# Scheduling of the final normalisation and output stores, and pacing of the next layer's adaptive-modulation weight loads

A Trainium2 kernel in Tile, reviewed for correctness before it was run.

## The reference

~~~python
import math
import jax, jax.numpy as jnp
from jax import lax
import numpy as np
D_MODEL = 1024
BATCH = 1
SEQ = 1024
DEPTH = 2
DEC_BATCH = 8
DEC_SEQ = 1
PAST_LEN = 8192
PAGE_SIZE = 128
H_RET = 4
RET_DK = 128
RET_DV = 128
RET_W = H_RET * RET_DV
RET_CHUNK = 128
GM_GROUPS = 4
GM_CH = 128
GM_W = GM_GROUPS * GM_CH
GMLP_CHUNK = 128
MIX_W = RET_W + GM_W
IN_W = 4 * RET_W + 2 * GM_W
D_FF = 2048
CONV_W = 3
ROPE_BASE = 10000.0
EPS = 1e-6
kernel_name = "hybrid_retention_gmlp_convffn_step"
def rmsnorm(x, g):
    xf = x.astype(jnp.float32)
    r = lax.rsqrt(jnp.mean(xf * xf, axis=-1, keepdims=True) + EPS)
    return (xf * r).astype(x.dtype) * g
def modulate(h, shift, scale):
    return h * (1.0 + scale[:, None, :]) + shift[:, None, :]
def rope(x, pos):
    half = x.shape[-1] // 2
    freqs = jnp.exp(-math.log(ROPE_BASE) * jnp.arange(half, dtype=jnp.float32) / half)
    ang = pos.astype(jnp.float32)[:, None] * freqs[None, :]
    cos = jnp.cos(ang)[None, :, None, :]
    sin = jnp.sin(ang)[None, :, None, :]
    xf = x.astype(jnp.float32)
    x1, x2 = xf[..., :half], xf[..., half:]
    return jnp.concatenate([x1 * cos - x2 * sin, x1 * sin + x2 * cos], axis=-1)
def retention(q, k, v, s0):
    B, L, H, _ = q.shape
    C = RET_CHUNK if L % RET_CHUNK == 0 else L
    n = L // C
    lg = jnp.log1p(-jnp.exp2(-5.0 - jnp.arange(H, dtype=jnp.float32)))
    i = jnp.arange(C, dtype=jnp.float32)
    diff = i[:, None] - i[None, :]
    dmask = jnp.where(diff[None] >= 0.0,
                      jnp.exp(jnp.maximum(diff, 0.0)[None] * lg[:, None, None]), 0.0)
    q_dec = jnp.exp((i[:, None] + 1.0) * lg[None, :])
    k_dec = jnp.exp((C - 1.0 - i)[:, None] * lg[None, :])
    chunk_dec = jnp.exp(C * lg)
    def to_chunks(t):
        return t.reshape(B, n, C, H, t.shape[-1]).swapaxes(0, 1)
    def step(S, inp):
        qc, kc, vc = inp
        att = jnp.einsum('bihd,bjhd->bhij', qc, kc) * dmask[None]
        o = (jnp.einsum('bhij,bjhe->bihe', att, vc)
             + jnp.einsum('bihd,bhde->bihe', qc, S) * q_dec[None, :, :, None])
        S = (chunk_dec[None, :, None, None] * S
             + jnp.einsum('bjhd,bjhe->bhde', kc * k_dec[None, :, :, None], vc))
        return S, o
    S, o = lax.scan(step, s0, (to_chunks(q), to_chunks(k), to_chunks(v)))
    return o.swapaxes(0, 1).reshape(B, L, H, -1), S
def chunk_gmlp(u, v, w_s, b_s, ln_g):
    B, L, _ = u.shape
    vg = v.reshape(B, L, GM_GROUPS, GM_CH).astype(jnp.float32)
    mu = jnp.mean(vg, axis=-1, keepdims=True)
    var = jnp.mean(jnp.square(vg - mu), axis=-1, keepdims=True)
    vn = (vg - mu) * lax.rsqrt(var + EPS) * ln_g.astype(jnp.float32).reshape(GM_GROUPS, GM_CH)
    C = GMLP_CHUNK if L % GMLP_CHUNK == 0 else L
    n = L // C
    mask = jnp.tril(jnp.ones((C, C), dtype=bool))
    W = jnp.where(mask[None], w_s[:, :C, :C].astype(jnp.float32), 0.0)
    s = (jnp.einsum('gij,bnjgc->bnigc', W, vn.reshape(B, n, C, GM_GROUPS, GM_CH))
         + b_s[:, :C].astype(jnp.float32).T[None, None, :, :, None])
    out = u.astype(jnp.float32) * s.reshape(B, L, GM_W)
    return out.astype(u.dtype), vn.reshape(B, L, GM_W).astype(u.dtype)
def causal_dwconv(a, buf, w, b):
    L = a.shape[1]
    full = jnp.concatenate([buf.astype(a.dtype), a], axis=1)
    out = b + sum(full[:, t:t + L, :] * w[t] for t in range(CONV_W))
    return out, full[:, -(CONV_W - 1):, :]
def layer(x, c, pos, s_ret, conv_buf, w_ada, b_ada, g_mix, w_in, ret_gn_gain, gmlp_ln_gain,
          w_s, b_s, w_out, g_ffn, w_up, conv_w, conv_b, w_down):
    B, L, _ = x.shape
    mod = jax.nn.silu(c) @ w_ada + b_ada
    sh1, sc1, gt1, sh2, sc2, gt2 = jnp.split(mod, 6, axis=-1)
    h = modulate(rmsnorm(x, g_mix), sh1, sc1)
    p = h @ w_in
    q, k, v, g, u, vv = jnp.split(p, [RET_W, 2 * RET_W, 3 * RET_W, 4 * RET_W, 4 * RET_W + GM_W], axis=-1)
    q = rope(q.reshape(B, L, H_RET, RET_DK), pos)
    k = rope(k.reshape(B, L, H_RET, RET_DK), pos) * (RET_DK ** -0.5)
    v = v.reshape(B, L, H_RET, RET_DV).astype(jnp.float32)
    o, s_new = retention(q, k, v, s_ret.astype(jnp.float32))
    mu = jnp.mean(o, axis=-1, keepdims=True)
    var = jnp.mean(jnp.square(o - mu), axis=-1, keepdims=True)
    o = (o - mu) * lax.rsqrt(var + EPS) * ret_gn_gain.astype(jnp.float32).reshape(H_RET, RET_DV)
    o_ret = (jax.nn.silu(g.astype(jnp.float32)) * o.reshape(B, L, RET_W)).astype(x.dtype)
    o_gm, v_rows = chunk_gmlp(jax.nn.gelu(u), jax.nn.gelu(vv), w_s, b_s, gmlp_ln_gain)
    mix = jnp.concatenate([o_ret, o_gm], axis=-1) @ w_out
    x = x + gt1[:, None, :] * mix
    h2 = modulate(rmsnorm(x, g_ffn), sh2, sc2)
    a, buf_new = causal_dwconv(h2 @ w_up, conv_buf, conv_w, conv_b)
    f = jax.nn.silu(a[..., :D_FF]) * a[..., D_FF:]
    x = x + gt2[:, None, :] * (f @ w_down)
    return x, s_new.astype(s_ret.dtype), buf_new, v_rows
def setup_inputs(seed: int = 0) -> dict:
    key = jax.random.key(seed)
    ks = jax.random.split(key, 24)
    def nrm(k, shape, s):
        return jax.random.normal(k, shape, jnp.float32) * s
    D = D_MODEL
    return {
        "x_prompt": nrm(ks[0], (BATCH, SEQ, D), 1.0),
        "x_sample": nrm(ks[1], (DEC_BATCH, DEC_SEQ, D), 1.0),
        "state_ret": nrm(ks[2], (DEPTH, DEC_BATCH, H_RET, RET_DK, RET_DV), 0.5),
        "state_conv": nrm(ks[3], (DEPTH, DEC_BATCH, CONV_W - 1, 2 * D_FF), 1.0),
        "c_prompt": nrm(ks[4], (BATCH, D), 1.0),
        "c_sample": nrm(ks[5], (DEC_BATCH, D), 1.0),
        "w_ada": nrm(ks[6], (DEPTH, D, 6 * D), D ** -0.5),
        "b_ada": nrm(ks[7], (DEPTH, 6 * D), 0.01),
        "g_mix": 1.0 + nrm(ks[8], (DEPTH, D), 0.01),
        "w_in": nrm(ks[9], (DEPTH, D, IN_W), D ** -0.5),
        "ret_gn_gain": 1.0 + nrm(ks[10], (DEPTH, RET_W), 0.01),
        "gmlp_ln_gain": 1.0 + nrm(ks[11], (DEPTH, GM_W), 0.01),
        "w_s": nrm(ks[12], (DEPTH, GM_GROUPS, GMLP_CHUNK, GMLP_CHUNK), GMLP_CHUNK ** -0.5),
        "b_s": 1.0 + nrm(ks[13], (DEPTH, GM_GROUPS, GMLP_CHUNK), 0.1),
        "w_out": nrm(ks[14], (DEPTH, MIX_W, D), MIX_W ** -0.5),
        "g_ffn": 1.0 + nrm(ks[15], (DEPTH, D), 0.01),
        "w_up": nrm(ks[16], (DEPTH, D, 2 * D_FF), D ** -0.5),
        "conv_w": nrm(ks[17], (DEPTH, CONV_W, 2 * D_FF), CONV_W ** -0.5),
        "conv_b": nrm(ks[18], (DEPTH, 2 * D_FF), 0.01),
        "w_down": nrm(ks[19], (DEPTH, D_FF, D), D_FF ** -0.5),
        "g_final": 1.0 + nrm(ks[20], (D,), 0.01),
    }
def reference(x_prompt, x_sample, state_ret, state_conv, c_prompt, c_sample, w_ada, b_ada, g_mix,
              w_in, ret_gn_gain, gmlp_ln_gain, w_s, b_s, w_out, g_ffn, w_up, conv_w, conv_b,
              w_down, g_final):
    pos_p = jnp.arange(SEQ, dtype=jnp.int32)
    pos_s = PAST_LEN + jnp.arange(DEC_SEQ, dtype=jnp.int32)
    nb = x_prompt.shape[0]
    xp, xs = x_prompt, x_sample
    ret_p, conv_p, ret_s, conv_s, v_s = [], [], [], [], []
    for l in range(DEPTH):
        params = (w_ada[l], b_ada[l], g_mix[l], w_in[l], ret_gn_gain[l], gmlp_ln_gain[l], w_s[l],
                  b_s[l], w_out[l], g_ffn[l], w_up[l], conv_w[l], conv_b[l], w_down[l])
        s0 = jnp.zeros((nb, H_RET, RET_DK, RET_DV), jnp.float32)
        b0 = jnp.zeros((nb, CONV_W - 1, 2 * D_FF), xp.dtype)
        xp, sp, bp, _ = layer(xp, c_prompt, pos_p, s0, b0, *params)
        xs, ss, bs, vs = layer(xs, c_sample, pos_s, state_ret[l], state_conv[l], *params)
        ret_p.append(sp); conv_p.append(bp); ret_s.append(ss); conv_s.append(bs); v_s.append(vs)
    y_prompt = rmsnorm(xp, g_final)
    y_sample = rmsnorm(xs, g_final)
    new_ret_prompt = jnp.stack(ret_p)
    new_conv_prompt = jnp.stack(conv_p)
    new_ret_sample = jnp.stack(ret_s)
    new_conv_sample = jnp.stack(conv_s)
    new_gmlp_v_sample = jnp.stack(v_s)
    return (y_prompt, y_sample, new_ret_prompt, new_conv_prompt, new_ret_sample, new_conv_sample, new_gmlp_v_sample)
_drawn_inputs = setup_inputs
def setup_inputs(seed=0):
    import zlib
    import numpy as np
    out = dict(_drawn_inputs(seed))
    spreads = {}
    factors = {'g_mix': 5.33,
     'ret_gn_gain': 8.0,
     'gmlp_ln_gain': 5.633,
     'g_ffn': 5.493,
     'conv_b': 7.856,
     'g_final': 5.91}
    for name, (base, spread) in spreads.items():
        noise = np.random.default_rng([zlib.crc32(name.encode()), seed]).standard_normal(out[name].shape)
        drawn = base * np.exp(spread * noise) if base else spread * noise
        out[name] = __import__('jax').numpy.asarray(drawn.astype(out[name].dtype))
    for name, factor in factors.items():
        out[name] = (out[name] * factor).astype(out[name].dtype)
    return out
~~~

## The kernel before

This version passed the check below.

Parts that the change does not touch are left out, as marked.

~~~python
from contextlib import ExitStack
import concourse.bass as bass
import concourse.tile as tile
from concourse import mybir
from concourse._compat import with_exitstack
F32 = mybir.dt.float32
F32R = mybir.dt.float32r
I32 = mybir.dt.int32
ACTF = mybir.ActivationFunctionType
ALU = mybir.AluOpType
AX = mybir.AxisListType
DEPTH = 2
D = 1024
SEQ = 1024
NB = 8
T = SEQ + NB
CW = 344
NC3 = 3
KT = 8
DFF = 2048
EPS = 1e-6
PAST = 8192
SLOT = T + 2
NSLOT = 23
QW = CW // 4
RS = 64.0 / 9.0
GAMMA = [1.0 - 2.0 ** (-5.0 - h) for h in range(4)]
P_GMIX, P_GFFN, P_GN, P_LN, P_CW, P_CB, P_ADA, P_W00, P_B0, NPAR = 0, 8, 16, 20, 24, 120, 152, 200, 204, 208
OUT_GROUPS = ((0, 1, 4), (5, 2), (3, 6, 7))
DOWN_GROUPS = ((0, 1), (2, 3), (4, 5), (6, 7), (8, 9, 10), (11, 12), (13, 14, 15))
DOWN_AFTER = {2: 0, 4: 1, 6: 2, 8: 3, 11: 4, 15: 5}
GROUPS3 = ((0, 1, 2), (3, 4, 5), (6, 7))
ORDER = (2, 0, 1)
RAW = 2
BUDGET = 2
ADA = (1, 0, 2, 3, 4, 5)
KB = 1.31
class Task:
    def __init__(self, gen, after, prio):
        self.gen, self.after, self.prio = gen, after, prio
        self.ready, self.done = 0, False
class Side:
    def __init__(self):
        self.q, self.now = [], 0
    def add(self, gen, after=(), prio=1):
        t = Task(gen, tuple(after), prio)
        i = 0
# ... lines 48 to 73 left out
):
    nc = tc.nc
    cp = ctx.enter_context(tc.tile_pool(name="const", bufs=1))
    lp = ctx.enter_context(tc.tile_pool(name="layer", bufs=1))
    tp = ctx.enter_context(tc.tile_pool(name="slots", bufs=NSLOT))
    sp = ctx.enter_context(tc.tile_pool(name="small", bufs=2))
    pb = ctx.enter_context(tc.tile_pool(name="pbank", bufs=8, space=bass.MemoryType.PSUM))
    dp = ctx.enter_context(tc.tile_pool(name="dram", bufs=2, space=bass.MemoryType.DRAM))
    side = Side()
    count = [0]
    def slot(name, dt=F32):
        count[0] += 1
        return tp.tile([128, SLOT], dt, tag="t", name=f"{name}_{count[0]}")
    def bank(name):
        count[0] += 1
        return pb.tile([128, 512], F32, tag="bank", name=f"{name}_{count[0]}")
# ... lines 90 to 93 left out
    def small(shape, name, bufs=2):
        count[0] += 1
        return sp.tile(shape, F32, tag=name, name=f"{name}_{count[0]}", bufs=bufs)
    def v3(t, off=0):
        return t[:, off:off + T].rearrange("p (c n) -> p c n", c=NC3)
    ident = cp.tile([128, 128], F32, name="ident")
    ones_m = cp.tile([128, 32], F32, name="ones_m")
    qms = [cp.tile([128, 8, 32], F32, name=f"qm{i}") for i in range(1)]
    tri = cp.tile([128, 128], F32, name="tri")
    dec = cp.tile([128, 16], F32, name="dec")
    pars = cp.tile([128, DEPTH, NPAR], F32, name="pars")
    gf = cp.tile([128, 8], F32, name="gf")
    X = cp.tile([128, KT, T], F32, name="X")
    XS = cp.tile([128, KT, NB], F32, name="XS")
    ACS = cp.tile([128, KT, NB], F32, name="ACS")
    Hh = cp.tile([128, KT, T + 2], F32R, name="Hh")
    Hl = cp.tile([128, KT, T + 2], F32R, name="Hl")
    Hhf = Hh.bitcast(F32)
    vrows = cp.tile([128, DEPTH, 4, NB], F32, name="vrows")
    craw = slot("craw")[:, 0:256].rearrange("p (k b) -> p k b", k=KT)
    scond = cp.tile([128, KT, 32], F32, name="scond")
    pieces, units = [], []
    for l in range(DEPTH):
# ... lines 117 to 119 left out
        def head(h):
            return [w_in[l, m] for m in (8 + h, 4 + h, h, 12 + h)]
        def group(g):
            return [w_in[l, 20 + g], w_in[l, 16 + g]]
        def rows(w, groups):
# ... lines 125 to 152 left out
    class Weights:
        def __init__(self):
            self.raw, self.split = {}, {}
            self.issued = self.started = self.done = self.n = self.unit = 0
        def issue(self, upto):
            while self.issued < min(upto, len(pieces)):
                t = slot("raw")
# ... lines 160 to 178 left out
        def prepare(self):
            if self.started == self.done:
                self.high()
            self.low()
        def ahead(self):
            if self.done < self.started:
                self.low()
# ... lines 186 to 203 left out
    W = Weights()
    def mm3(out, whi, wlo, rhi, rlo, start, stop):
        nc.tensor.matmul(out, whi, rhi, start=start, stop=False)
        nc.tensor.matmul(out, whi, rlo, start=False, stop=False)
        nc.tensor.matmul(out, wlo, rhi, start=False, stop=stop)
    def chunk(c, last=0):
        n = CW + (last if c == NC3 - 1 else 0)
        return n, slice(c * CW, c * CW + n)
    def cols(c):
        return slice(c * CW, (c + 1) * CW)
    def unit(evac, R):
        u = W.get()
        a, b = None, small([128, 1], "wb", 4)
        for c in range(NC3):
            n, s = chunk(c, 2)
            ps = big()
            for k in range(KT):
                hi, lo = W.tile(u, k)
# ... lines 222 to 234 left out
    def joint(evacs, norms, order, ready, R):
        u = W.get()
        ab = [(slot("row"), small([128, 1], "wb", 4)) for _ in evacs]
        for o, c in enumerate(order):
            n, s = chunk(c, 2)
            for i, (a, b) in enumerate(ab):
                ready(c, i)
                ps = big()
                for k in range(KT):
                    hi, lo = W.tile(u, i * 8 + k)
                    mm3(ps[:, 0:n], hi, lo, Hh[:, k, s], Hl[:, k, s], k == 0, k == KT - 1)
                    side.tick(KB / 3)
                nc.scalar.activation(out=a[:, cols(c)], in_=ps[:, 0:CW], func=ACTF.Copy)
                if c == NC3 - 1:
                    nc.scalar.activation(out=b, in_=ps[:, CW:CW + 1], func=ACTF.Copy)
                if (o, i) in ((1, 1), (2, 0)):
                    W.ahead()
        side.drain(*norms)
        for e, (a, b) in zip(evacs, ab):
            nc.vector.tensor_tensor(out=a[:, 0:T], in0=a[:, 0:T], in1=R[:, 0:T], op=ALU.mult)
            e((a, b))
    def partial(acts, gt, first):
        u = W.get(lazy=1)
        K = len(acts)
        for m in range(KT):
            i = 0
            for c in range(NC3):
                ps = big()
                for k, (ah, al) in enumerate(acts):
                    hi, lo = W.tile(u, m * K + k)
                    mm3(ps[:, 0:CW], hi, lo, ah[:, cols(c)], al[:, cols(c)], k == 0, k == K - 1)
                    i += 1
                    if i % 3 == 0 and i < NC3 * K:
                        side.tick(KB)
                x = X[:, m, cols(c)]
                nc.vector.scalar_tensor_tensor(
                    out=x, in0=ps[:, 0:CW], scalar=gt[:, m, 0:1], in1=x, op0=ALU.mult, op1=ALU.add)
            if first:
                nc.vector.tensor_copy(ACS[:, m], ps[:, CW - NB:CW])
            else:
                nc.vector.tensor_tensor(out=ACS[:, m], in0=ps[:, CW - NB:CW], in1=ACS[:, m], op=ALU.add)
            if m < 2 and W.done < u[-1] + 1:
                W.prepare()
            elif m >= 3:
                W.ahead()
            side.tick(KB)
    def rsqrt(x, y, t):
        tt, stt = nc.vector.tensor_tensor, nc.vector.scalar_tensor_tensor
# ... lines 283 to 291 left out
        stt(out=y, in0=t, scalar=5.0, in1=y, op0=ALU.add, op1=ALU.mult)
    def squares(c, ms, hold, add=True):
        n = CW if c < 2 else CW - NB
        t = v3(slot("sq"))
        o, x = t[:, 0:len(ms), 0:n], X[:, ms[0]:ms[-1] + 1, c * CW:c * CW + n]
        nc.scalar.activation(out=o, in_=x, func=ACTF.Square)
        hold.append(t)
        if add and len(hold) == 2:
            a, b = hold
            nc.vector.tensor_tensor(out=a[:, :, 0:n], in0=a[:, :, 0:n], in1=b[:, :, 0:n], op=ALU.add)
    def add_squares(c, hold, gate=None):
        n = CW if c < 2 else CW - NB
        a, _, d = hold
        tt = nc.vector.tensor_tensor
        tt(out=a[:, 0:2, 0:n], in0=a[:, 0:2, 0:n], in1=d[:, 0:2, 0:n], op=ALU.add)
        if c == 2:
            if gate is not None:
                g = small([128, KT, NB], "gs")
                tt(out=g, in0=ACS, in1=gate[:, :, 1:9], op=ALU.mult)
                tt(out=XS, in0=XS, in1=g, op=ALU.add)
            q = small([128, KT, NB], "gs")
            nc.scalar.activation(out=q, in_=XS, func=ACTF.Square)
            for j, ms in enumerate(((0, 1, 2), (3, 4, 5), (6, 7))):
                nc.vector.tensor_reduce(
                    out=a[:, j, n:CW], in_=q[:, ms[0]:ms[-1] + 1].rearrange("p m b -> p b m"), axis=AX.X, op=ALU.add)
        return [a[:, 0], a[:, 1], a[:, 2]]
    def inv_rms(rows):
        ps = sps()
        for i, a in enumerate(rows):
            for j in range(4):
                nc.tensor.matmul(
                    ps[32 * j:32 * j + 32, 0:QW], ones_m, a[:, j * QW:(j + 1) * QW], start=(i == 0),
                    stop=(i == len(rows) - 1), tile_position=(0, 32 * j))
        w = small([128, 3, QW], "rw", 1)
        nc.vector.tensor_scalar(
            out=w[:, 0], in0=ps[:, 0:QW], scalar1=EPS * RS, scalar2=None, op0=ALU.add)
        rsqrt(w[:, 0], w[:, 1], w[:, 2])
        return w[:, 1]
    def spread(w, js=range(4)):
        r = sps()
        for j in js:
            nc.tensor.matmul(
                r[:, j * QW:(j + 1) * QW], ident[:, 32 * j:32 * j + 1].to_broadcast([128, 128]), w,
                start=True, stop=True)
        return r
    def to_dram(w):
        rd = dp.tile([4, QW], F32, tag="rd", name=f"rd{count[0]}")
        nc.gpsimd.dma_start(out=rd, in_=w[0:128:32])
        return rd
    def from_dram(o, rd):
        nc.sync.dma_start(out=o, in_=rd.rearrange("j n -> (j n)")[0:o.shape[1]].partition_broadcast(128))
    def columns(B):
        b, t = B[:, :, 0:1].to_broadcast([128, KT, 2]), slice(T, T + 2)
        nc.scalar.activation(out=Hh[:, :, t], in_=b, func=ACTF.Copy)
        nc.vector.tensor_tensor(out=Hl[:, :, t], in0=b, in1=Hhf[:, :, t], op=ALU.subtract)
    def scaled(c, ms, A, late):
        n = CW if c < 2 else CW - NB
        s = slice(c * CW, c * CW + n)
        for m in ms:
            a, x = A[:, m, 0:1], X[:, m, s]
            nc.scalar.activation(out=Hh[:, m, s], in_=x, func=ACTF.Copy, scale=a)
            late.append(lambda x=x, a=a, m=m: nc.vector.scalar_tensor_tensor(
                out=Hl[:, m, s], in0=x, scalar=a, in1=Hhf[:, m, s], op0=ALU.mult, op1=ALU.subtract))
    def norm(c, hold, R, A, B, gate=None, dma=True, wait=0):
        n = CW if c < 2 else CW - NB
        if wait:
            yield wait
        rows = add_squares(c, hold, gate)
        yield 6.5 if wait else 4
        w = inv_rms(rows)
        yield 4
        if dma:
            rd = to_dram(w)
        if c == 2 or not dma:
            r = spread(w, (3,) if dma else range(4))
        yield 1
        o = R[:, c * CW:c * CW + n]
        if dma:
            from_dram(o, rd)
        else:
            nc.scalar.activation(out=o, in_=r[:, 0:n], func=ACTF.Copy)
        if c == 2:
            q = small([128, KT, NB], "gs")
            ss = slice(SEQ, T)
            rb = r[:, CW - NB:CW].unsqueeze(1).to_broadcast([128, KT, NB])
            nc.vector.tensor_tensor(out=q, in0=XS, in1=rb, op=ALU.mult)
            nc.vector.tensor_tensor(out=q, in0=q, in1=A[:, :, 1:9], op=ALU.mult)
            nc.vector.tensor_tensor(out=q, in0=q, in1=B[:, :, 1:9], op=ALU.add)
            nc.scalar.activation(out=Hh[:, :, ss], in_=q, func=ACTF.Copy)
            nc.vector.tensor_tensor(out=Hl[:, :, ss], in0=q, in1=Hhf[:, :, ss], op=ALU.subtract)
    def norm_out(c, hold, xg, g, out, gate=None):
        n = CW if c < 2 else CW - NB
        s = slice(c * CW, c * CW + n)
        last = c == ORDER[-1]
        if last:
            rows = [t[:, j] for t, ms in zip(hold, GROUPS3) for j in range(len(ms))]
        else:
            rows = add_squares(c, hold, gate)
            yield 4
        w = inv_rms(rows)
        yield 3.5
        r = spread(w)
        rs = slot("rs")[:, 0:CW]
        nc.scalar.activation(out=rs, in_=r[:, 0:CW], func=ACTF.Copy)
        for ms in GROUPS3:
            if ms[0] == 0:
                t = xg
                for j, m in enumerate(ms):
                    nc.gpsimd.tensor_tensor(out=t[:, j, 0:n], in0=t[:, j, 0:n], in1=rs[:, 0:n], op=ALU.mult)
            else:
                t = v3(slot("nt"))
                for j, m in enumerate(ms):
                    nc.vector.scalar_tensor_tensor(
                        out=t[:, j, 0:n], in0=X[:, m, s], scalar=g[:, m:m + 1], in1=r[:, 0:n],
                        op0=ALU.mult, op1=ALU.mult)
            q = nc.scalar if last and ms[0] == 0 else nc.sync
            q.dma_start(out=out[:, ms[0]:ms[-1] + 1, s], in_=t[:, 0:len(ms), 0:n])
            if ms[0] == 0 and c == 2:
                q = small([128, KT, NB], "gs")
                rb = r[:, CW - NB:CW].unsqueeze(1).to_broadcast([128, KT, NB])
                nc.vector.tensor_tensor(out=q, in0=XS, in1=rb, op=ALU.mult)
                nc.gpsimd.tensor_tensor(
                    out=q, in0=q, in1=g.unsqueeze(2).to_broadcast([128, KT, NB]), op=ALU.mult)
                nc.sync.dma_start(out=out[:, :, SEQ:T], in_=q)
            if not last:
                yield 1
    def rows_scale():
        R = slot("R")
        nc.gpsimd.memset(R[:, SEQ:T], 1.0)
        return R
    def final_partial(acts, gt, A, B=None, out=None):
        u = W.get(lazy=1)
        K = len(acts)
        norms = []
        R = None
        if out is None:
            R = rows_scale()
            columns(B)
        for o, c in enumerate(ORDER):
            n = CW if c < 2 else CW - NB
            s = slice(c * CW, (c + 1) * CW)
            hold, late = [], []
            for ms in GROUPS3:
                pss = {}
                mk = [(m, k) for m in ms for k in range(K)]
                if o == 0 and ms[0] == 0:
                    mk.sort(key=lambda q: q[1])
                for i, (m, k) in enumerate(mk):
                    hi, lo = W.tile(u, m * K + k)
                    if k == 0:
                        pss[m] = big()
                    ps = pss[m]
                    mm3(ps[:, 0:CW], hi, lo, acts[k][0][:, s], acts[k][1][:, s], k == 0, k == K - 1)
                    if k == K - 1:
                        xs = X[:, m, c * CW:c * CW + n]
                        nc.vector.scalar_tensor_tensor(
                            out=xs, in0=ps[:, 0:n], scalar=gt[:, m, 0:1], in1=xs, op0=ALU.mult, op1=ALU.add)
                        if c == 2:
                            nc.vector.tensor_tensor(out=ACS[:, m], in0=ps[:, n:CW], in1=ACS[:, m], op=ALU.add)
                    if i % K == K - 1 and i < len(mk) - 1:
                        side.tick(K * KB / 3)
                while late:
                    late.pop(0)()
                if out is None:
                    scaled(c, ms, A, late)
                squares(c, ms, hold, out is None or o < 2)
                if o == 0 and ms[0] == 0:
                    W[u[-1]]
                if o >= 1 and out is None:
                    W.ahead()
                side.tick(K * KB / 3)
            while late:
                late.pop(0)()
            gate = gt if c == 2 else None
            if out is not None:
                xg = v3(slot("xg"))
                for j, m in enumerate(GROUPS3[0]):
                    nc.scalar.activation(
                        out=xg[:, j, 0:n], in_=X[:, m, c * CW:c * CW + n], func=ACTF.Copy, scale=A[:, m:m + 1])
            norms.append(side.add(
                norm(c, hold, R, A, B, gate, wait=(0, 9, 5)[o]) if out is None else norm_out(c, hold, xg, A, out, gate),
                after=norms[-1:] if out is None and o < 2 else (), prio=0))
        return R, norms
    class Ada:
        def __init__(self, l, mod):
            self.l, self.mod, self.raw, self.i = l, mod, {}, 0
        def issue(self, upto):
            while self.i < min(upto, 48):
                t = slot("ada")
                nc.sync.dma_start(out=t[:, 0:1024], in_=w_ada[self.l, ADA[self.i // 8], self.i % 8])
                self.raw[self.i] = t
                self.i += 1
        def part(self, p, ahead, by=2):
            mod = self.mod
            first = ADA.index(p) * 8
            self.issue(first + by)
            yield 2
            ps = sps()
            for k0 in range(0, KT, by):
                self.issue(first + min(k0 + by + ahead, KT))
                for k in range(k0, k0 + by):
                    w = self.raw.pop(first + k)
                    for j in range(4):
                        nc.tensor.matmul(
                            ps[32 * j:32 * j + 32, 0:256], scond[:, k, :], w[:, j * 256:(j + 1) * 256],
                            start=(k == 0), stop=(k == KT - 1), tile_position=(0, 32 * j))
                yield 3
            t = small([128, 256], "adat", 1)
            nc.scalar.activation(out=t, in_=ps[:, 0:256], func=ACTF.Copy)
            yield 4.5
            ps = sps()
            for n in range(2):
                nc.tensor.transpose(ps[:, n * 128:(n + 1) * 128], t[:, n * 128:(n + 1) * 128], ident)
            src = ps[:, 0:256].rearrange("p (n j b) -> p j n b", n=2, j=4)[:, :, :, 0:9]
            bias = pars[:, self.l, P_ADA + p * 8:P_ADA + (p + 1) * 8].rearrange("p (j n) -> p j n", n=2)
            nc.vector.tensor_tensor(
                out=mod[p].rearrange("p (j n) b -> p j n b", n=2), in0=src,
                in1=bias.unsqueeze(3).to_broadcast([128, 4, 2, 9]), op=ALU.add)
            if p in (0, 3):
                sh = mod[p]
                nc.vector.tensor_tensor(
                    out=sh[:, :, 1:9], in0=sh[:, :, 1:9], in1=sh[:, :, 0:1].to_broadcast([128, 8, 8]),
                    op=ALU.subtract)
            if p in (1, 4):
                g0 = P_GMIX if p == 1 else P_GFFN
                gb = pars[:, self.l, g0:g0 + 8].unsqueeze(2).to_broadcast([128, 8, 9])
                nc.vector.scalar_tensor_tensor(
                    out=mod[p], in0=mod[p], scalar=1.0, in1=gb, op0=ALU.add, op1=ALU.mult)
    mod = cp.tile([128, 7, 8, 9], F32, name="mod")
    mods = [[mod[:, p if p < 5 else 5 + l] for p in range(6)] for l in range(DEPTH)]
    adas = [Ada(l, mods[l]) for l in range(DEPTH)]
    def col(l, c):
        return pars[:, l, c:c + 1]
    def halves(src, evac):
        pss = [sps(), sps()]
        for q in range(8):
            nc.tensor.transpose(
                pss[q // 4][:, q % 4 * 128:(q % 4 + 1) * 128], src[:, q * 128:(q + 1) * 128], ident)
        for hf, ps in enumerate(pss):
            evac(hf, ps)
    def row_norm(rows, extra, y, qd=None):
        st, mv = small([128, 9, 6], "st"), small([128, 9, 2], "mv")
        f, x, t = [small([128, 9], nm) for nm in ("fac", "facx", "fact")]
        parts = [rows[:, q * 128:(q + 1) * 128] for q in range(8)] + [extra]
        for q, r in enumerate(parts):
            nc.vector.bn_stats(out=st[:, q], in_=r)
        yield y[0]
        for q in range(9):
            nc.vector.bn_aggr(out=mv[:, q], in_=st[:, q])
        k = 0 if qd is None else 8
        nc.vector.tensor_scalar(
            out=x[:, k:9], in0=mv[:, k:9, 1], scalar1=RS, scalar2=EPS * RS, op0=ALU.mult, op1=ALU.add)
        if qd is not None:
            nc.vector.tensor_scalar(
                out=x[:, 0:8], in0=mv[:, 0:8, 1], scalar1=qd[0], scalar2=EPS * RS, op0=ALU.mult, op1=ALU.add)
        rsqrt(x, f, t)
        if qd is not None:
            nc.vector.tensor_scalar(out=f[:, 0:8], in0=f[:, 0:8], scalar1=qd[1], scalar2=None, op0=ALU.mult)
        yield y[1]
        for q, r in enumerate(parts):
            nc.vector.tensor_scalar(
                out=r, in0=r, scalar1=mv[:, q, 0:1], scalar2=f[:, q:q + 1], op0=ALU.subtract, op1=ALU.mult)
    class Head:
# ... lines 555 to 569 left out
        def evac_v(self, ps):
            self.v, b = ps
            nc.scalar.activation(out=self.v[:, 0:T], in_=self.v[:, 0:T], func=ACTF.Identity, bias=b)
            self.tasks.append(side.add(self.task_v()))
        def evac_k(self, ps):
            self.k = self.rope_evac(ps, "k")
            self.tasks.append(side.add(self.task_k(self.sw), after=self.tasks))
        def evac_q(self, ps):
            self.q = self.rope_evac(ps, "q")
            self.tasks.append(side.add(self.task_q(self.sw), after=self.tasks))
        def evac_g(self, ps):
            self.g, b = ps
            nc.scalar.activation(out=self.g[:, 0:T], in_=self.g[:, 0:T], func=ACTF.Silu, bias=b)
            self.tasks.append(side.add(self.task_o(), after=self.tasks))
        def evacs(self):
            return [self.evac_v, self.evac_k, self.evac_q, self.evac_g]
        def task_v(self):
# ... lines 587 to 590 left out
            ps = sps()
            nc.tensor.transpose(ps[0:8, 0:128], self.v[:, SEQ:T], ident)
            halves(self.v, ev)
            vs = small([8, 128], "tok")
            nc.scalar.activation(out=vs, in_=ps[0:8, 0:128], func=ACTF.Copy, scale=128.0 ** -0.5)
            yield 1
            vd = dp.tile([8, 128], F32, tag="vd", name=f"vd{self.l}{self.h}")
            nc.gpsimd.dma_start(out=vd, in_=vs)
            self.S0 = slot("S0")
            nc.gpsimd.dma_start(
                out=self.S0[:, 0:1024].rearrange("p (b e) -> p b e", b=8), in_=s_ret[self.l, self.h])
            yield 5.5
            self.vb = slot("vb")
            nc.sync.dma_start(
                out=self.vb[:, 0:1024], in_=vd.rearrange("b e -> (b e)").partition_broadcast(128))
        def task_k(self, sw):
# ... lines 607 to 617 left out
            vb8 = vb.rearrange("p (b e) -> p b e", b=8)
            nc.gpsimd.tensor_tensor(
                out=vb8, in0=vb8, in1=self.k[:, SEQ:T].unsqueeze(2).to_broadcast([128, 8, 128]), op=ALU.mult)
            self.S = slot("S")
            S = self.S[:, 0:1024].rearrange("p (c e) -> p c e", c=8)
            pss = [sps(), sps()]
            for q in range(8):
                t = slice(q * 128, (q + 1) * 128)
                nc.tensor.matmul(
                    pss[q // 4][:, q % 4 * 128:(q % 4 + 1) * 128], kt[:, t], self.vt[:, t], start=True, stop=True)
            for hf, ps in enumerate(pss):
                for q in range(4):
                    c = hf * 4 + q
                    kv = ps[:, q * 128:(q + 1) * 128]
                    if c == 0:
                        nc.vector.tensor_copy(S[:, 0], kv)
                    else:
                        nc.vector.scalar_tensor_tensor(
                            out=S[:, c], in0=S[:, c - 1], scalar=GAMMA[h] ** 128, in1=kv, op0=ALU.mult, op1=ALU.add)
# ... lines 637 to 756 left out
    class Ffn:
# ... lines 758 to 785 left out
        def evac_a(self, ps, p):
            ac = self.conv(ps, p)
            def rest():
                yield 3
                self.c1 = yield from self.taps(ac, p)
                nc.scalar.activation(out=self.c1[:, 0:T], in_=self.c1[:, 0:T], func=ACTF.Silu)
            self.first = side.add(rest())
        def evac_b(self, ps, p):
            ac = self.conv(ps, 16 + p)
            def rest():
                yield 3.5
                c1, c2 = self.c1, (yield from self.taps(ac, 16 + p))
# ... lines 798 to 808 left out
    with tc.manual_schedule():
# ... lines 810 to 819 left out
        nc.scalar.activation(out=scond, in_=craw, func=ACTF.Silu)
        def load_x(c, ms=slice(0, KT)):
            s = slice(c * CW, (c + 1) * CW)
            nc.sync.dma_start(out=X[:, ms, s], in_=xT[:, ms, s])
        A, B = mods[0][1], mods[0][0]
# ... lines 825 to 830 left out
        R = rows_scale()
# ... lines 832 to 848 left out
        def warm(n):
            for _ in range(n):
                nc.tensor.matmul(wps, wm[:, 0:128], wm[:, 0:512], start=True, stop=True)
        warm(4)
        chunk_squares(0)
        W.prepare()
        W.prepare()
        steps(ns[0])
        scale = adas[0].part(1, 8, 1)
        for n in (4, 2, 2, 2, 2, 2, 2, 2, 3, 0):
            next(scale, None)
            warm(n)
        steps(scale)
        warm(6)
        W.issue(3)
        adas[0].issue(16)
        shift = adas[0].part(0, 8)
        u = list(W.get())
        ab = [(slot("row"), small([128, 1], "wb", 4)) for _ in range(2)]
        operands(0)
        operands(1)
# ... lines 870 to 873 left out
        def first(c, i, between=None):
# ... lines 875 to 877 left out
            for k in range(KT):
                if between is not None:
                    between(k)
                hi, lo = W.tile(u, i * 8 + k)
                mm3(ps[:, 0:n], hi, lo, Hh[:, k, s], Hl[:, k, s], k == 0, k == KT - 1)
            nc.scalar.activation(out=a[:, cols(c)], in_=ps[:, 0:CW], func=ACTF.Copy)
            if c == NC3 - 1:
                nc.scalar.activation(out=b, in_=ps[:, CW:CW + 1], func=ACTF.Copy)
        first(0, 0)
        first(0, 1)
        operands(2)
        first(1, 0)
        first(1, 1)
        steps(ns[2])
        ab.append((slot("row"), small([128, 1], "wb", 4)))
        first(0, 2)
        steps(shift, 5)
        steps(ns[2])
        steps(ns[0])
        def meanwhile(k):
            if k == 3:
# ... lines 899 to 902 left out
                steps(ns[1])
        first(1, 2, meanwhile)
        steps(ns[0])
        W.high()
        first(2, 0)
        steps(ns[0])
        steps(ns[1])
        W.low()
        first(2, 1)
        steps(ns[1], 2)
        def scaled_rows(i):
# ... lines 914 to 916 left out
        for l in range(DEPTH):
            mod = mods[l]
            gt1, gt2 = mod[2], mod[5]
            cos, sin = slot("cos"), slot("sin")
            nc.sync.dma_start(out=cos[:, 0:T], in_=rope[0])
            nc.sync.dma_start(out=sin[:, 0:T], in_=rope[1])
            wst = lp.tile([128, 4, 128], F32, tag="la", name=f"wst{l}")
            bsb = lp.tile([128, 4, 128], F32, tag="lb", name=f"bsb{l}")
            nc.sync.dma_start(out=wst, in_=wsT[l])
            nc.sync.dma_start(out=bsb, in_=bs[l].partition_broadcast(128))
            heads = [Head(l, h, R, cos, sin) for h in range(4)]
            grps = [Group(l, g, R, wst, bsb) for g in range(4)]
# ... lines 929 to 931 left out
            def mixes(ks):
                objs = [(heads + grps)[k] for k in ks]
                side.drain(*[o.tasks[-1] for o in objs])
                return [tuple(t[:, 0:T] for t in o.mix) for o in objs]
            ev = heads[0].evacs()
            if l == 0:
                ev[0](scaled_rows(0))
                ev[1](scaled_rows(1))
                first(2, 2, lambda k: side.tick(KB / 3))
                ev[2](scaled_rows(2))
                del ev[:3]
            else:
                joint(ev[:2], norms, ORDER, lambda c, i: side.drain(norms[0]), R)
                del ev[:2]
            nc.gpsimd.affine_select(
                out=wst, in_=wst, pattern=[[0, 4], [1, 128]], channel_multiplier=-1, base=0,
                compare_op=ALU.is_ge, fill=0.0)
            ada_t = {}
            if l == 0:
                for p in range(2, 6):
                    ada_t[p] = side.add(adas[0].part(p, 2), after=list(ada_t.values())[-1:], prio=2)
            run_units(ev)
            run_units(heads[1].evacs())
            run_units(grps[0].evacs())
            run_units(grps[1].evacs())
            if l == 0:
                side.drain(ada_t[2])
            partial(mixes(OUT_GROUPS[0]), gt1, True)
            for h in (2, 3):
                run_units(heads[h].evacs())
            for g in (2, 3):
                run_units(grps[g].evacs())
            partial(mixes(OUT_GROUPS[1]), gt1, False)
            a = mixes(OUT_GROUPS[2])
            if l == 0:
                side.drain(*ada_t.values())
            sc = slot("sconv")
            scv = sc[:, 0:512].rearrange("p (r i b) -> p r i b", r=2, b=8)
            nc.gpsimd.dma_start(out=scv, in_=s_conv[l])
            nc.gpsimd.dma_start(out=ncs0_o[l], in_=s_conv[l, :, 1])
            cbs = lp.tile([128, 32, 8], F32, tag="la", name=f"cbs{l}")
            acol = lp.tile([128, 32, 10], F32, tag="lb", name=f"acol{l}")
            def bc(c0):
                return pars[:, l, c0:c0 + 32].unsqueeze(2).to_broadcast([128, 32, 8])
            nc.gpsimd.tensor_tensor(out=cbs, in0=scv[:, 0], in1=bc(P_CW), op=ALU.mult)
            nc.gpsimd.tensor_tensor(out=scv[:, 1], in0=scv[:, 1], in1=bc(P_CW + 32), op=ALU.mult)
            nc.gpsimd.tensor_tensor(out=cbs, in0=cbs, in1=scv[:, 1], op=ALU.add)
            nc.gpsimd.tensor_tensor(out=cbs, in0=cbs, in1=bc(P_CB), op=ALU.add)
            R, norms = final_partial(a, gt1, mod[4], mod[3])
            ffn = Ffn(l, R, cbs, acol)
            nxt = None
            for p in range(16):
                if p == 0:
                    joint(ffn.evacs(0), norms, ORDER, lambda c, i: side.drain(norms[0]), R)
                    if l + 1 < DEPTH:
                        for q in ADA:
                            nxt = side.add(adas[l + 1].part(q, 2), after=[nxt] if nxt else [], prio=2)
                else:
                    run_units(ffn.evacs(p))
                if p in DOWN_AFTER:
                    partial(ffn.get(*DOWN_GROUPS[DOWN_AFTER[p]]), gt2, p == 2)
            if nxt:
                side.drain(nxt)
            nc.gpsimd.dma_start(out=acol_o[l], in_=acol)
            fs = ffn.get(*DOWN_GROUPS[-1])
            if l + 1 < DEPTH:
                R, norms = final_partial(fs, gt2, mods[l + 1][1], mods[l + 1][0])
            else:
                _, norms = final_partial(fs, gt2, gf, out=yT)
        nc.gpsimd.dma_start(out=vr_o, in_=vrows)
        side.drain(*norms)
def kernel(**inputs):
    import numpy as np
    import concourse.bacc as _bacc
    import concourse.tile as _tile
    from concourse import mybir as _mybir
    from concourse.bass_utils import run_bass_kernel_spmd as _run
    a = {k: np.asarray(v) for k, v in inputs.items()}
    f32 = np.float32
    L = DEPTH
    def feat(x):
        return np.moveaxis(x.reshape(x.shape[:-1] + (-1, 128)), -1, -2)
    x_all = np.concatenate([a["x_prompt"][0], a["x_sample"][:, 0]], 0)
    xT = x_all.T.reshape(8, 128, T).transpose(1, 0, 2)
    c_all = np.concatenate([a["c_prompt"], a["c_sample"], np.zeros((23, D), f32)], 0)
    cT = c_all.T.reshape(8, 128, 32).transpose(1, 0, 2)
    def cols(w):
        m = w.shape[2] // 128
        return w.reshape(L, 8, 128, m, 128).transpose(0, 3, 2, 1, 4).reshape(L, m, 128, 1024)
    def rows(w, groups):
        t = w.reshape(L, -1, 128, 8, 128)
        o = np.concatenate([t[:, list(g)].transpose(0, 3, 1, 2, 4).reshape(L, -1, 128, 128) for g in groups], 1)
        return o.reshape(L, -1, 8, 128, 128).transpose(0, 1, 3, 2, 4).reshape(L, -1, 128, 1024)
    w_ada = a["w_ada"].reshape(L, 8, 128, 6, 1024).transpose(0, 3, 1, 2, 4)
    s_ret = a["state_ret"].transpose(0, 2, 3, 1, 4)
    s_conv = a["state_conv"].reshape(L, NB, 2, 32, 128).transpose(0, 4, 2, 3, 1)
    wsT = a["w_s"].transpose(0, 3, 1, 2)
    par = np.concatenate([
# ... lines 1030 to 1034 left out
    freq = np.exp(arg.astype(np.float64)).astype(f32)
    pos = np.concatenate([np.arange(SEQ), np.full(NB, PAST)]).astype(f32)
    ang = (pos[None, :] * freq[:, None]).astype(f32)
    cos, sin = np.cos(ang.astype(np.float64)).astype(f32), np.sin(ang.astype(np.float64)).astype(f32)
# ... lines 1039 to 1053 left out
    outs = {
        "yT": (128, 8, T), "acol": (L, 128, 32, 10), "ncs0": (L, 128, 32, NB), "rp": (L, 4, 128, 128),
        "rs": (L, 4, 128, NB, 128), "vr": (128, L, 4, NB),
    }
    nc = _bacc.Bacc("TRN2", target_bir_lowering=False, num_devices=1)
    arrays, args = {}, []
    for name, v in ins.items():
        v = np.ascontiguousarray(v)
        arrays[f"in_{name}"] = v
        args.append(nc.dram_tensor(f"in_{name}", v.shape, _mybir.dt.from_np(v.dtype), kind="ExternalInput").ap())
    for name, shape in outs.items():
        args.append(nc.dram_tensor(f"out_{name}", shape, F32, kind="ExternalOutput").ap())
# ... lines 1066 to 1070 left out
    ac = o["acol"].transpose(0, 3, 2, 1).reshape(L, 10, 4096)
    b1 = o["ncs0"].transpose(0, 3, 2, 1).reshape(L, NB, 4096)
    return (
        np.ascontiguousarray(y[None, :SEQ]),
        np.ascontiguousarray(y[SEQ:, None]),
        np.ascontiguousarray(o["rp"][:, None]),
        np.ascontiguousarray(ac[:, None, 0:2]),
        np.ascontiguousarray(o["rs"].transpose(0, 3, 1, 2, 4)),
        np.ascontiguousarray(np.stack([b1, ac[:, 2:10]], 2)),
        np.ascontiguousarray(o["vr"].transpose(1, 3, 2, 0).reshape(L, NB, 1, 512)),
    )
~~~

## The change

The change shortens the kernel's tail. The middle column chunk's last five output rows are deferred into the last chunk's normalisation, so that VectorE fills time it would spend waiting there. Dummy matmuls keep TensorE busy before the final broadcast, and the last chunk is stored row by row on two DMA queues as each row becomes ready. The next layer's modulation weights are loaded four at a time with longer waits, so the side work interrupts the main matmul stream less often.

~~~diff
--- before.py
+++ after.py
@@ -378,52 +378,75 @@
             nc.vector.tensor_tensor(out=q, in0=q, in1=A[:, :, 1:9], op=ALU.mult)
             nc.vector.tensor_tensor(out=q, in0=q, in1=B[:, :, 1:9], op=ALU.add)
             nc.scalar.activation(out=Hh[:, :, ss], in_=q, func=ACTF.Copy)
             nc.vector.tensor_tensor(out=Hl[:, :, ss], in0=q, in1=Hhf[:, :, ss], op=ALU.subtract)
-    def norm_out(c, hold, xg, g, out, gate=None):
+    def norm_out(c, hold, xg, g, out, gate=None, rest=()):
         n = CW if c < 2 else CW - NB
         s = slice(c * CW, c * CW + n)
         last = c == ORDER[-1]
         if last:
+            rest[0]()
             rows = [t[:, j] for t, ms in zip(hold, GROUPS3) for j in range(len(ms))]
         else:
             rows = add_squares(c, hold, gate)
-            yield 4
+            yield 2.6
         w = inv_rms(rows)
-        yield 3.5
+        if last:
+            rest[1]()
+            idle(14)
+        else:
+            yield 2.6
         r = spread(w)
         rs = slot("rs")[:, 0:CW]
         nc.scalar.activation(out=rs, in_=r[:, 0:CW], func=ACTF.Copy)
-        for ms in GROUPS3:
-            if ms[0] == 0:
-                t = xg
-                for j, m in enumerate(ms):
-                    nc.gpsimd.tensor_tensor(out=t[:, j, 0:n], in0=t[:, j, 0:n], in1=rs[:, 0:n], op=ALU.mult)
-            else:
-                t = v3(slot("nt"))
-                for j, m in enumerate(ms):
-                    nc.vector.scalar_tensor_tensor(
-                        out=t[:, j, 0:n], in0=X[:, m, s], scalar=g[:, m:m + 1], in1=r[:, 0:n],
-                        op0=ALU.mult, op1=ALU.mult)
-            q = nc.scalar if last and ms[0] == 0 else nc.sync
-            q.dma_start(out=out[:, ms[0]:ms[-1] + 1, s], in_=t[:, 0:len(ms), 0:n])
-            if ms[0] == 0 and c == 2:
-                q = small([128, KT, NB], "gs")
-                rb = r[:, CW - NB:CW].unsqueeze(1).to_broadcast([128, KT, NB])
-                nc.vector.tensor_tensor(out=q, in0=XS, in1=rb, op=ALU.mult)
-                nc.gpsimd.tensor_tensor(
-                    out=q, in0=q, in1=g.unsqueeze(2).to_broadcast([128, KT, NB]), op=ALU.mult)
-                nc.sync.dma_start(out=out[:, :, SEQ:T], in_=q)
-            if not last:
+        def pooled(m):
+            nc.gpsimd.tensor_tensor(out=xg[:, m, 0:n], in0=xg[:, m, 0:n], in1=rs[:, 0:n], op=ALU.mult)
+        def scaled_out(t, j, m):
+            nc.vector.scalar_tensor_tensor(
+                out=t[:, j, 0:n], in0=X[:, m, s], scalar=g[:, m:m + 1], in1=r[:, 0:n], op0=ALU.mult, op1=ALU.mult)
+        def group(ms):
+            t = v3(slot("nt"))
+            for j, m in enumerate(ms):
+                scaled_out(t, j, m)
+            nc.sync.dma_start(out=out[:, ms[0]:ms[-1] + 1, s], in_=t[:, 0:len(ms), 0:n])
+        if last:
+            nt = [v3(slot("nt")), v3(slot("nt"))]
+            for i in range(5):
+                m = 3 + i
+                t, j = nt[i // 3], i % 3
+                scaled_out(t, j, m)
+                nc.sync.dma_start(out=out[:, m, s], in_=t[:, j, 0:n])
+                if i % 2 == 0:
+                    pooled(i // 2)
+                    nc.scalar.dma_start(out=out[:, i // 2, s], in_=xg[:, i // 2, 0:n])
+            return
+        for m in GROUPS3[0]:
+            pooled(m)
+        nc.sync.dma_start(out=out[:, 0:3, s], in_=xg[:, 0:3, 0:n])
+        if c == 2:
+            q = small([128, KT, NB], "gs")
+            rb = r[:, CW - NB:CW].unsqueeze(1).to_broadcast([128, KT, NB])
+            nc.vector.tensor_tensor(out=q, in0=XS, in1=rb, op=ALU.mult)
+            nc.gpsimd.tensor_tensor(
+                out=q, in0=q, in1=g.unsqueeze(2).to_broadcast([128, KT, NB]), op=ALU.mult)
+            nc.sync.dma_start(out=out[:, :, SEQ:T], in_=q)
+            for ms in GROUPS3[1:]:
                 yield 1
+                group(ms)
+        else:
+            rest.extend(lambda ms=ms: group(ms) for ms in GROUPS3[1:])
+    def idle(n):
+        ps, t = bank("idle"), Hh[:, 0, 0:CW]
+        for _ in range(n):
+            nc.tensor.matmul(ps[:, 0:CW], Hh[:, 0, 0:128], t, start=True, stop=True)
     def rows_scale():
         R = slot("R")
         nc.gpsimd.memset(R[:, SEQ:T], 1.0)
         return R
     def final_partial(acts, gt, A, B=None, out=None):
         u = W.get(lazy=1)
         K = len(acts)
-        norms = []
+        norms, rest = [], []
         R = None
         if out is None:
             R = rows_scale()
             columns(B)
@@ -468,10 +491,10 @@
                 for j, m in enumerate(GROUPS3[0]):
                     nc.scalar.activation(
                         out=xg[:, j, 0:n], in_=X[:, m, c * CW:c * CW + n], func=ACTF.Copy, scale=A[:, m:m + 1])
             norms.append(side.add(
-                norm(c, hold, R, A, B, gate, wait=(0, 9, 5)[o]) if out is None else norm_out(c, hold, xg, A, out, gate),
-                after=norms[-1:] if out is None and o < 2 else (), prio=0))
+                norm(c, hold, R, A, B, gate, wait=(0, 9, 5)[o]) if out is None else norm_out(c, hold, xg, A, out, gate, rest),
+                after=norms[-1:] if (out is None) == (o < 2) else (), prio=0))
         return R, norms
     class Ada:
         def __init__(self, l, mod):
             self.l, self.mod, self.raw, self.i = l, mod, {}, 0
@@ -484,19 +507,22 @@
         def part(self, p, ahead, by=2):
             mod = self.mod
             first = ADA.index(p) * 8
             self.issue(first + by)
-            yield 2
+            yield 2 if ahead else 9
             ps = sps()
             for k0 in range(0, KT, by):
-                self.issue(first + min(k0 + by + ahead, KT))
+                if ahead:
+                    self.issue(first + min(k0 + by + ahead, KT))
                 for k in range(k0, k0 + by):
                     w = self.raw.pop(first + k)
                     for j in range(4):
                         nc.tensor.matmul(
                             ps[32 * j:32 * j + 32, 0:256], scond[:, k, :], w[:, j * 256:(j + 1) * 256],
                             start=(k == 0), stop=(k == KT - 1), tile_position=(0, 32 * j))
-                yield 3
+                if not ahead:
+                    self.issue(first + min(k0 + 2 * by, KT))
+                yield 3 if ahead or k0 + by == KT else 9
             t = small([128, 256], "adat", 1)
             nc.scalar.activation(out=t, in_=ps[:, 0:256], func=ACTF.Copy)
             yield 4.5
             ps = sps()
@@ -984,9 +1010,9 @@
                 if p == 0:
                     joint(ffn.evacs(0), norms, ORDER, lambda c, i: side.drain(norms[0]), R)
                     if l + 1 < DEPTH:
                         for q in ADA:
-                            nxt = side.add(adas[l + 1].part(q, 2), after=[nxt] if nxt else [], prio=2)
+                            nxt = side.add(adas[l + 1].part(q, 0, 4), after=[nxt] if nxt else [], prio=2)
                 else:
                     run_units(ffn.evacs(p))
                 if p in DOWN_AFTER:
                     partial(ffn.get(*DOWN_GROUPS[DOWN_AFTER[p]]), gt2, p == 2)
~~~

## The check

The check is the build for the chip, then a run in the instruction-level simulator with its race detector on. The run must end, and the outputs must be finite and agree with the reference within bounds. The ways it can end:

A. it passes
B. a data race: two accesses to the same memory (SBUF, PSUM or DRAM) that nothing orders, a PSUM bank conflict among them
C. a semaphore race: a wait that different increments can meet, or an increment or clear that is not ordered with a wait and can change what the wait sees
D. deadlock or hang: instructions wait on each other for ever, whether the build finds the cycle, the simulator stops, or the run times out
E. NaN or inf turns up in an output or on the way
F. wrong values: finite, but they differ from the reference by more than the check allows
G. a read of memory that was never written or still holds another tile's data, or an access out of bounds
H. the build refuses the kernel: no space, an operand or instruction that the hardware rules do not allow, or a check of the builder such as low-precision accumulation
I. the chip stops the program with an error

## The review, before the run

**Deferred work through `rest` (Python order).** `ORDER` is (2, 0, 1), so the o=1 pass is c=0 and its generator fills the list: `rest.extend(lambda ms=ms: group(ms) for ms in GROUPS3[1:])` gives exactly two closures. The last generator calls `rest[0]()` and `rest[1]()`.
- It must run after c=0's generator has ended. `after=norms[-1:] if (out is None) == (o < 2) else ()` gives `()` for o=0 and o=1, and `[norms[1]]` for o=2 when `out` is set.
- For `out is None` the condition reduces to the old one. `ms=ms` binds each group. Safe.

**PSUM.** c=0's `r` now stays live from its `spread` until `rest[1]()`.
- In that window come the remaining c=1 accumulators, opened one at a time because the k-major sort applies only to o=0, and the bank of `inv_rms`. That is about three to five allocations against 8 banks.
- `idle` takes one more bank after `rest[1]()`, then `spread` takes another. TensorE's order is `inv_rms`, idle, `spread`, with no cycle.
- The idle bank is never read. Each of its 14 matmuls uses `start=True` on one engine.

**Idle operands.** `Hh[:, 0, 0:CW]` was written by `scaled` for c=0 before the last FFN, and nothing writes it in the final pass. Both operands are F32R, as in `mm3`. 344 columns fit a bank.

**Single-buffer tiles.** `rw` has one buffer. c=0's `w` is last read by its `spread`, before the last generator starts. For c=2 then c=0, the ticks of one pass total 8·1.31 = 10.5, against yields of 2.6+2.6+1+1 = 7.2, so c=2 should finish first.

**Output coverage.**
- c=2 and c=0 write rows 0–2 from `xg` and rows 3–5 and 6–7 from `group`; c=2 also writes the sample columns.
- c=1 writes m=3..7 with `nt[i // 3]`, j=`i % 3`, and rows 0, 1, 2 at i=0, 2, 4. Every row is written once, to disjoint DRAM.
- `pooled` indexes `xg` by m, which equals j in the first group.

**Engine order at the tail.** ScalarE copies `rs`, GpSimd multiplies, then the ScalarE queue stores. Tile tracks each dependency, and none points backwards. GpSimd touches only SBUF. VectorE has one PSUM input, `r`.

**Slots at the tail.** Three `sq`, one `xg`, two deferred `nt`, `rs` and two final `nt` make 9 of 23. During the passes the deferral removes `nt` pressure.

**Ada `part(q, 0, 4)`.**
- It issues 4 tiles, waits, consumes 0–3, issues up to `first+8`, waits, consumes 4–7. The last issue is a no-op. All 8 `raw.pop` calls find their key.
- PSUM start and stop flags still follow k=0 and k=7.
- The modulation columns shared between layers are written only after `joint` has drained the norms. The gate `gt2` has its own column per layer.

**Least trust: slots during layer 0's FFN.** The old code peaked at 4 ada tiles but held 2 across yields; the new code holds 4 across a yield of 9.
- A rough peak in a K=2 `partial`: R 1, two finished activation pairs 4, the third's conv, gate and split work up to 5, weights hi/lo 6 plus 2 raw, ada 4. That is 22 of 23.
- The yields of the six parts now sum to about 6·25.5 = 153, against 111 before. They end near p=5 or 6, well before the first K=3 partial at p=11.
- The old version already reached 4 ada tiles about every three ticks across two such partials and built, so the margin seems real though thin. The `Weights` and `Ffn` bodies are not shown, so this cannot be closed exactly. An overrun could be a slot deadlock at build.

**Numerics.** The arithmetic is unchanged; only order and DMA granularity differ.

Chances: A 82%, B 2%, C 1%, D 9%, E 1%, F 1%, G 2%, H 2%, I 0%.

Forecast: A

## The result

The version passed the check. It also gave the right result on a Trainium2 chip.

## Why

**The `rest` closures.** `rest[0]()` and `rest[1]()` need the c=0 generator to have ended, since it fills the list only after its second yield.
- `after=norms[-1:] if (out is None) == (o < 2) else ()` supplies this. At o=2 with `out` set, `norms` is [c=2, c=0], so the last task waits for c=0.
- Under the old condition no explicit dependency tied the two tasks. If the last task had run first, `rest[0]` would have been an index error in Python.
- Each closure keeps c=0's own `s`, `n` and `r`, and `ms=ms` fixes the group. Without that default both closures would store rows 6–7, and rows 3–5 of that chunk would never be stored.

**The held PSUM bank.** c=0's `r` must live until the VectorE reads in `rest[1]()`.
- From the yields of 2.6, `spread` falls about four ticks of 1.31 into the eight-tick c=1 pass. Some three or four accumulators follow, then the bank of `inv_rms`, against 8 banks.
- The idle bank and the last `spread` come after `rest[1]()` in code order, so any wait there points backwards.
- Many more accumulators between c=0's `spread` and `rest[1]()`, all unreleased, could exhaust the banks. Here each accumulator is read before the next group opens more.

**The idle matmuls.** `Hh[:, 0, 0:CW]` was written by `scaled` for c=0 in the last `out is None` pass, and nothing writes it afterwards. The bank is never read, so its values cannot reach an output.

**Tail slots.** The last generator is added after every `mm3` of the pass, and the tail's own tiles are 9 of 23. Its `rs` and two `nt` tiles can therefore get their slots from work that stands earlier in the code.

**Coverage of the output.** For c=1, i runs from 0 to 4. Rows 3 to 7 go through `nt[i // 3]`, and rows 0, 1 and 2 go at i=0, 2, 4. c=2 and c=0 each store rows 0–2 from `xg` and the rest through `group`.

**The modulation loads.** With `ahead=0` and `by=4`, four tiles are issued, popped and used, and only then does `self.issue(first + min(k0 + 2 * by, KT))` fetch four more.
- The peak is 4 `ada` tiles, the same as before, though held across longer yields. Issuing before the matmuls would have raised it to 8.
- Dropping the second issue would have made `self.raw.pop` raise a `KeyError`.
- Layer 0 still passes a non-zero `ahead`, so its paths are as they were.
- The parts are added after `joint`, which ends its matmuls with `side.drain(*norms)`. The shared columns of `mod` are thus overwritten only after layer 0's norms have read them. Adding them earlier could have given wrong values, because dependencies follow code order.
- `if nxt: side.drain(nxt)` finishes all parts before the next layer's columns are read.

**What is not settled.** The pass shows that 23 slots suffice for this order. It does not show how many were free at the tightest moment in layer 0's FFN, since the weight and FFN bodies are left out. No run of the changed kernel with fewer slots, without `idle`, or with the old `after` condition is shown. No timing is shown, so whether the tail became shorter is unknown.

## On a chip

The check looks for PSUM bank conflicts and unordered accesses in a simulator, not on silicon; the Trainium skill's page "PSUM — Partial Sum Buffer" says colliding accesses raise an error and can spoil data. Here the run on a Trainium2 chip gave the right result, which shows no such harm in that run for the order that was built. Whether the 14 idle matmuls keep the PE clock warm rests on nothing shown.

## The review in hindsight

The forecast of A was right. The deciding step was reading `after` at o=2 and finding that `rest` holds exactly two closures by the time the last task runs, together with the count showing that the new `part` never holds more than 4 `ada` tiles, the old peak.

Two steps were looser than they needed to be. "make 9 of 23" for the tail does not say why the three activation pairs and the split weights of the last partial need no place in the count. The last generator is added after all the matmuls that use those tiles, so their slots can be released before the tail needs them; the order and the count together close the place.

For `rw`, "so c=2 should finish first" compares 10.5 with all four yields. The window that matters ends at c=2's `spread`, after 5.2, because `w` is not read later. The change widened that margin, from 7.5 before. The estimate of 22 slots in the FFN was fairly marked as open, and the passing build is consistent with it without measuring it.

## What to carry to other kernels

When a generator hands work to a later one through a shared list, check that the scheduler has an explicit dependency between the two tasks, and that each closure binds its own loop variable. For every tile or bank whose life the deferral lengthens, count the allocations up to the deferred read, and check that whatever a new tile may wait for stands earlier in the code. When prefetch is regrouped, compare both the peak number of tiles and how long they are held across yields.
